# A change to a kernel

A Trainium2 kernel in raw Bass. Each change is traced through the code before it is run; then its result is given, and at the end why.

## The inputs

From the reference program:

~~~python
D_MODEL = 1024
BATCH = 1
SEQ = 512
DEPTH = 1
PLE_DIM = 256
N_HEADS = 8
HEAD_DIM = 64
N_KV_HEADS = 2
HEADS_PER_GROUP = N_HEADS // N_KV_HEADS
L_CMP = 32
D_STRIDE = 16
CMP_HIDDEN = 256
L_SLC = 64
N_SEL = 16
WINDOW = 512
Q_BLOCK = 128
N_BUCKETS = 32
MAX_EXACT = N_BUCKETS // 2
MAX_DISTANCE = 128
D_CONV = D_MODEL // 2
CONV_WIDTH = 31
D_FF = 2816
FFN_CONV_WIDTH = 3
EPS = 1e-6
NEG = -1e30
FORCE = 1e4
N_CONV_IN = 2 * D_CONV
N_Q = N_HEADS * HEAD_DIM
N_KV = 6 * N_KV_HEADS * HEAD_DIM
N_NSA_GATE = 3 * N_HEADS
N_MERGE = 2 * D_MODEL
N_IN = N_CONV_IN + N_Q + N_KV + N_NSA_GATE + N_MERGE
_first_inputs = first_inputs
_narrow_inputs = first_inputs
DEPTH_2 = 2
N_MIXERS = 2
N_HYENA = (DEPTH_2 + 1) // 2
N_RWKV = DEPTH_2 // 2
RMS_EPS = 1e-6
HY_ORDER = 2
HY_N_PROJ = HY_ORDER + 1
HY_SHORT_CONV = 3
HY_EMB = 33
HY_BANDS = (HY_EMB - 1) // 2
HY_FILTER_WIDTH = 64
HY_DECAY_TARGET = 1e-2
HY_FAST_DECAY_PCT = 0.3
HY_SLOW_DECAY_PCT = 1.5
RW_HEAD = 64
RW_DECAY_LORA = 64
def setup_inputs(seed=0):
    out = dict(first_inputs(seed))
    for name, value in second_inputs(seed + 1).items():
        if name != "x":
            out[name + "_2"] = value
    for name, value in third_inputs(seed + 2).items():
        if name != "x":
            out[name + "_3"] = value
    return out
def setup_inputs(seed=0):
    import zlib
    import numpy as np
    out = dict(_drawn_inputs(seed))
    spreads = {}
    factors = {}
    for name, (base, spread) in spreads.items():
        noise = np.random.default_rng([zlib.crc32(name.encode()), seed]).standard_normal(out[name].shape)
        drawn = base * np.exp(spread * noise) if base else spread * noise
        out[name] = jnp.asarray(drawn.astype(out[name].dtype))
    for name, factor in factors.items():
        out[name] = (out[name] * factor).astype(out[name].dtype)
    return out
~~~

## The kernel

This version passes the check below. Parts that the changes do not touch are left out, as marked.

~~~python
from contextlib import ExitStack
import numpy as np
import concourse.bass as bass
from concourse import mybir
ALU = mybir.AluOpType
ACT = mybir.ActivationFunctionType
F32 = mybir.dt.float32
F32R = mybir.dt.float32r
U32 = mybir.dt.uint32
AX = mybir.AxisListType.X
P = 128
SEQ = 512
D = 1024
KT = D // P
JT = SEQ // P
# ... lines 16 to 37 left out
def pairs(eng, count, body):
    if count >= 4:
        with eng.Fori(0, count // 2) as i:
            body(0, i)
            body(1, i)
    else:
        for i in range(count // 2):
            body(0, i)
            body(1, i)
    if count % 2:
        body(0, count // 2)
class Core:
    def __init__(self, nc, aps, layout, ctx):
# ... lines 51 to 57 left out
        self.cols = sb("columns_sb", list(aps["columns"].shape))
        self.const = sb("constants_sb", list(aps["constants"].shape))
        self.banks = ctx.enter_context(nc.psum_tensor("banks", [P, 8, 512], F32))
# ... lines 61 to 66 left out
    def col(self, name, i=0, n=1):
        at = self.layout["columns"][name][0]
        return self.cols[:, bass.ds(i + at, n)] if not isinstance(i, int) else self.cols[:, at + i:at + i + n]
    def con(self, name):
        at, n = self.layout["constants"][name]
        return self.const[:, at:at + n]
# ... lines 73 to 78 left out
    def feed(self, sp, count, used, per=1, base=0):
# ... lines 80 to 85 left out
        if self.first + count + SLOTS > self.total:
            for c in range(count):
                load(c % 2, c // 2)
        else:
            pairs(sp, count, load)
# ... lines 91 to 93 left out
    S = {s: G.nc.alloc_semaphore(f"{name}_{s}") for s in semaphores}
# ... lines 95 to 97 left out
        G.cleared = list(S.values())
# ... lines 99 to 102 left out
def root_spread(pe, G, bank, spread):
    for j in range(JT):
        of = G.roots[:, j:j + 1]
        of = bass.AP(tensor=of.tensor, offset=of.offset, ap=[of.ap[0], [0, P]])
        mm = pe.matmul(G.banks[:, bank, j * P:(j + 1) * P], of, G.con("ident"), start=True, stop=True)
# ... lines 108 to 114 left out
def rms_pe(pe, G, S, sq, bank):
    for k in range(KT):
        pe.wait_ge(S["squared"], k + 1)
        mm = pe.matmul(G.banks[:, bank, :], G.con("ones"), sq[:, k, :], start=(k == 0), stop=(k == KT - 1))
# ... lines 119 to 129 left out
def project(pe, G, p, m, bank, rhs, k_tiles=KT, first_wait=None):
# ... lines 131 to 142 left out
def keep_running(pe, G, bank, count):
    for n in range(count):
        pe.matmul(G.banks[:, bank, 0:448], G.con("ones"), G.const[:, 0:448], start=True, stop=True)
# ... lines 146 to 149 left out
NORM = ("centred", "squared", "square_sums", "gathered", "columns", "var_done", "root_done", "rstd_done", "spread", "scaled", "shifted")
def norm_pe(pe, G, N, sq, gathered, inverse, bank):
    for k in range(KT):
        side = slice(k % 2 * (P // 2), (k % 2 + 1) * (P // 2))
        pe.wait_ge(N["squared"], k + 1)
        mm = pe.matmul(G.banks[side, bank, :], G.con("ones")[:, 0:P // 2], sq[:, k, :], start=(k < 2), stop=(k >= KT - 2))
# ... lines 156 to 158 left out
    for j in range(JT):
        mm = pe.matmul(G.banks[:, bank + 1, j:j + 1], gathered[:, j * P:(j + 1) * P], G.con("ones")[:, 0:1], start=True, stop=True)
    mm.then_inc(N["columns"], 1)
    pe.wait_ge(N["rstd_done"], 1)
    for j in range(JT):
        of = inverse[:, j:j + 1]
        of = bass.AP(tensor=of.tensor, offset=of.offset, ap=[of.ap[0], [0, P]])
        mm = pe.matmul(G.banks[:, bank + 2, j * P:(j + 1) * P], of, G.con("ident"), start=True, stop=True)
# ... lines 167 to 181 left out
def norm_dve(dve, G, N, gathered, inverse, bank):
    dve.wait_ge(N["square_sums"], 2)
    dve.tensor_copy(gathered[:, :], G.banks[:, bank, :]).then_inc(N["gathered"], 1)
    dve.wait_ge(N["columns"], 1)
# ... lines 186 to 192 left out
def feed_forward(G, name, gain, taps, act_func, shift=0, keep=1.0, norms=(), root=False):
# ... lines 194 to 199 left out
    with ExitStack() as ctx:
        S = stage(G, name, ctx, "squared", "square_added", "summed", "mean_done", "root_done", "rstd_done", "x_first", "x_high", "x_split",
                  "piece_high", "piece_split", "rounded", "split", "gate_val", "gate_scaled", "value_scaled", "centre", "tap",
                  "gate_tapped", "value_tapped", "activated", "hidden", "tile_high", "tile_split", "down_used", "down_done", "added",
                  *(f"{n}_{s}" for n in norms for s in NORM), "totalled", "total_summed", "stored",
                  "out_squared", "out_squares_added", "out_sums", "out_mean", "out_root", "out_inverse")
# ... lines 206 to 223 left out
        def pairs_from_one(eng, count, body):
            assert count % 2
            body(0, 0)
            with eng.Fori(0, count // 2) as i:
# ... lines 228 to 261 left out
        def _(pe):
            def up(p, i):
                first = isinstance(i, int) and p == i == 0
                for h in range(2):
# ... lines 266 to 280 left out
                    for m in range(2):
# ... lines 282 to 287 left out
                        if first and gain is not None and m == 1:
                            pe.wait_ge(S["square_added"], KT - 1)
                            pe.matmul(G.banks[:, 7, :], G.con("ones"), square_sum, start=True, stop=True).then_inc(S["summed"], 1)
# ... lines 291 to 316 left out
            if root:
                pe.wait_ge(S["out_squares_added"], KT - 2)
                for j in range(JT):
                    pe.matmul(G.banks[:, 4 + j, 0:1], square_sum[:, j * P:(j + 1) * P], G.con("ones")[:, 0:1], start=True, stop=False)
                pe.wait_ge(S["out_squared"], KT)
                for j in range(JT):
                    mm = pe.matmul(G.banks[:, 4 + j, 0:1], sq[:, 3, j * P:(j + 1) * P], G.con("ones")[:, 0:1], start=False, stop=True)
                mm.then_inc(S["out_sums"], 1)
            if norms:
                pe.wait_ge(S["totalled"], KT - 1)
                pe.matmul(G.banks[:, 4, :], G.con("ones"), square_sum, start=True, stop=True).then_inc(S["total_summed"], 1)
# ... lines 328 to 421 left out
        def _(dve):
# ... lines 423 to 461 left out
            def chunk(p, i):
                for h in range(2):
                    t = 4 * i + 2 * p + h
                    b = 4 * p + 2 * h
                    if conv:
                        for q, free in enumerate((S["gate_scaled"], S["value_scaled"])):
                            dve.wait_ge(S["gate_val"], 2 * t + q + 1)
                            dve.tensor_tensor(up_scaled[:, h, q, :], G.banks[:, b + q, :], rstd[:, :], ALU.mult).then_inc(free, 1)
# ... lines 470 to 536 left out
class Layout:
    def __init__(self):
        self.chunks, self.column_parts, self.columns, self.n_columns = [], [], {}, 0
# ... lines 540 to 559 left out
    def column(self, name, value):
        self.columns[name] = (self.n_columns, value.shape[1])
# ... lines 562 to 627 left out
def front(G, T):
# ... lines 629 to 635 left out
    with ExitStack() as ctx:
        S = stage(G, "front", ctx, *RMS, "x_0", "x_1", "x_2", "x_3", "constants", "columns", "onehot", "looked_up", "rows_done", "stored",
# ... lines 638 to 660 left out
        def _(sp):
            x = G.aps["x"].rearrange("(k p) n -> p k n", p=P)
            sp.dma_start(G.const[:, :], G.aps["constants"]).then_inc(S["constants"], 16)
# ... lines 664 to 667 left out
            sp.dma_start(G.cols[:, :], G.aps["columns"]).then_inc(S["columns"], 16)
# ... lines 669 to 705 left out
        def _(pe):
            pe.wait_ge(S["constants"], 16)
            for k in range(KT):
                pe.wait_ge(S["squared"], k + 1)
                mm = pe.matmul(G.banks[:, 7, :], G.con("ones"), x_squared[:, k, :], start=(k == 0), stop=(k == KT - 1))
# ... lines 711 to 725 left out
            for n in range(16):
# ... lines 727 to 733 left out
                if n == 0:
                    pe.wait_ge(S["columns"], 16)
# ... lines 736 to 782 left out
            for t in range(CT):
                mm = pe.matmul(G.banks[:, MEAN_BANK, :], G.con("ones"), T.conv[:, t, :], start=(t == 0), stop=(t == CT - 1))
# ... lines 785 to 798 left out
            for t in range(CT):
                pe.wait_ge(S["conv_squared"], t + 1)
                mm = pe.matmul(G.banks[:, SQUARE_BANK, :], G.con("ones"), work[:, t, :], start=(t == 0), stop=(t == CT - 1))
# ... lines 802 to 903 left out
        def _(dve):
            dve.memset(T.apad[:, :, 0:TAPS - 1], 0.0).then_inc(S["padded"], 1)
            dve.wait_ge(S["columns"], 16)
# ... lines 907 to 919 left out
            def convolve(first, last):
                for n in range(first, last):
# ... lines 922 to 961 left out
            dve.tensor_scalar(seen, seen, G.con("seen_cmp"), None, ALU.mult).then_inc(S["gates_done"], 1)
# ... lines 963 to 974 left out
def attention(G, T):
# ... lines 976 to 985 left out
    with ExitStack() as ctx:
        S = stage(G, "attn", ctx, "scored", "lowest", "expd", "inverted", "coefficient", "scaled", "turned", "copied", "weighed", "taken",
                  "rounded", "split", "mg_sum", "mg_done")
# ... lines 989 to 1010 left out
        def _(pe):
# ... lines 1012 to 1023 left out
            def turn(n):
                if n:
                    pe.wait_ge(S["copied"], n)
                for g in range(GROUPS):
                    pe.wait_ge(S["scaled"], 2 * n + g + 1)
                    for at in range(0, width(n), P):
                        w = min(P, width(n) - at)
                        mm = pe.transpose(G.banks[0:w, TURN + g, at:at + P], sc[:, n % 2, g, at:at + w], G.con("ident"))
# ... lines 1032 to 1142 left out
        S = stage(G, "mix", ctx, "opened", "attn_done", "gated", "mixed", "mixed_high", "mixed_split",
                  "rounded", "split", "out_done", "added")
# ... lines 1145 to 1258 left out
def head_select():
    gather, spread_out = np.zeros((P, KT, 2 * KT), np.float32), np.zeros((P, KT, P), np.float32)
    for m in range(KT):
        for p in range(P):
            gather[p, m, 2 * m + p // RW_N] = 1.0
            spread_out[2 * m + p // RW_N, m, p] = 1.0
# ... lines 1265 to 1297 left out
def parts_of_spectrum(pe, G, table, q, bank, even_odd, last_free=None):
# ... lines 1299 to 1307 left out
def embedding_and_filters(G, T):
# ... lines 1309 to 1312 left out
    with ExitStack() as ctx:
        S = stage(G, "ple", ctx, "x_first", "x_high", "x_split", "piece_high", "piece_split", "rounded", "split", "squared", "square_added", "summed",
                  "mean_done", "root_done", "rstd_done", "p_loaded", "p_high", "p_split", "gate_sum", "gate_scaled", "gate_done",
                  "embedded", "gated", "added",
                  "small_loaded", "decay_loaded", "layer_sum", "step", "bank_read", "sine_in", "sine_done", "mirrored",
                  "filter_sum", "tapped", "spectra", "even_copied", "joined",
                  "x_squared", "x_added", "x_sums", "x_mean", "x_root", "x_inverse", "x_spread", "x_rstd", "x_normed",
# ... lines 1320 to 1328 left out
        both = lambda of, s, j: T.u_x0[:, of, s * JT + j, :]
# ... lines 1330 to 1390 left out
        def _(pe):
# ... lines 1392 to 1412 left out
            for m in range(2, KT):
# ... lines 1414 to 1421 left out
                if m == 3:
                    pe.wait_ge(S["square_added"], KT - 1)
                    pe.matmul(G.banks[:, 7, :], G.con("ones"), square_sum, start=True, stop=True).then_inc(S["summed"], 1)
# ... lines 1425 to 1455 left out
            def sums(parts, bank, done):
                for j in range(JT):
                    for n, of in enumerate(parts):
                        mm = pe.matmul(G.banks[:, bank, j:j + 1], of[:, j * P:(j + 1) * P], G.con("ones")[:, 0:1],
# ... lines 1460 to 1483 left out
            for j in range(JT):
                of = second[:, 0, j:j + 1]
                of = bass.AP(tensor=of.tensor, offset=of.offset, ap=[of.ap[0], [0, P]])
                mm = pe.matmul(G.banks[:, H_BANK, j * P:(j + 1) * P], of, G.con("ident"), start=True, stop=True)
# ... lines 1488 to 1684 left out
def hyena_projection(G, T):
    nc = G.nc
    U_CHUNKS, X_CHUNKS = 4, 2
    with ExitStack() as ctx:
        S = stage(G, "hyin", ctx, "edges", "tile_sum", "biased", "centre", "left", "right", "product", "rounded", "split")
# ... lines 1690 to 1698 left out
        def landed_half(n):
            columns = slice(n % 2 * 256, n % 2 * 256 + 256)
            return G.chunk(n // 2, KT)[:, :, columns], [w[:, n % 2, :].rearrange("p (k n) -> p k n", k=KT) for w in w_parts]
# ... lines 1702 to 1773 left out
def hyena_convolution(G, T):
    nc = G.nc
    with ExitStack() as ctx:
        S = stage(G, "long", ctx, "turned", "copied", "spectra", "even_copied", "step", "joined", "product",
                  "back", "skipped", "gated", "out_done", "added", "w_high", "w_split", "w_used", "x_high", "x_split")
# ... lines 1779 to 1797 left out
        def _(pe):
            for t in range(KT):
                of = parity(T.uT[:, t, :])
                for s in range(JT):
                    mm = pe.transpose(G.banks[:, t, s * P:(s + 1) * P], of[:, s // 2, s % 2 * P:(s % 2 + 1) * P], G.con("ident"))
# ... lines 1803 to 1954 left out
RW_N = 64
# ... lines 1956 to 1959 left out
RW_GN_EPS = RW_N * 1e-5
DECAY_SCALE = -float(np.exp(-0.5))
FWD, BWD = 0, 1
SPILLED = 7
RESET_TILE = 5
MASKS = (LEVELS - FIRST_LEVEL) * RW_CHUNK + 4 * P + RW_N + RW_CHUNK + SUB + SUB * RW_CHUNK
def scan_masks():
    s, t = np.arange(P)[:, None] % RW_CHUNK, np.arange(RW_CHUNK)[None]
    out = []
    for l in range(FIRST_LEVEL, LEVELS):
        b = 1 << l
        for d in (FWD, BWD):
            opened = np.array([n * 2 * b + d * b + c for n in range(RW_CHUNK // (2 * b)) for c in range(b)])[None]
            out.append((s // (2 * b) == opened // (2 * b)) & ((s // b) % 2 != d))
    for before, upto in ((s < t, s <= t), (s > t, s >= t)):
        before, upto = before.astype(np.float32), upto.astype(np.float32)
# ... lines 1976 to 1982 left out
def lay_rwkv(L, a):
# ... lines 1984 to 1997 left out
    same = np.arange(P)[:, None] // RW_N == np.arange(P)[None] // RW_N
    L.constant("mean64", same.astype(np.float32) / RW_N)
# ... lines 2000 to 2010 left out
def rwkv_projection(G, T):
# ... lines 2012 to 2022 left out
    with ExitStack() as ctx:
        S = stage(G, "rwin", ctx, "root_spread", "root_kept", "h_ready", "neighbours", "edges", "delta", "lerped", "x_high", "x_low", "w_high", "w_low", "used", "summed_up",
                  "evacuated", "lora_in", "lora_used", "out_sum", "out_done", "g2_copied", "select", "raw", "keys_squared", "head_sum",
                  "floored", "rooted", "inverted", "norm_spread", "unit", "share", "mixed", "gained", "x_spilled", "unit_out",
                  "mixed_out", "gained_out", "key_in", "decays_in", "reset_in", "masks_in", "first_share", "first_key", "first_gain", "first_read",
                  "scanned", "opened", "exponents", "inverse_exp", "exps", "prepared", *(f"staged_out_{m}" for m in range(KT)))
# ... lines 2029 to 2171 left out
        def _(act):
# ... lines 2173 to 2230 left out
            for s in range(KT + 1, STEPS):
# ... lines 2232 to 2245 left out
                if s == 2 * KT + 3:
                    act.wait_ge(S["exponents"], 1)
                    act.activation(T.pe_end[:, FWD, :], F[:, RW_CHUNK - 1::RW_CHUNK], ACT.Exp, scale=DECAY_SCALE)
# ... lines 2249 to 2256 left out
        def _(dve):
# ... lines 2258 to 2286 left out
            rows_of = lambda n: T.AR[:, FWD, :, n, :].rearrange("p j (q t) -> p j q t", q=2)
# ... lines 2288 to 2382 left out
def rwkv_scan(G, T):
    nc = G.nc
    HALVES = 2 * KT
# ... lines 2386 to 2391 left out
    with ExitStack() as ctx:
        S = stage(G, "scan", ctx, "v_spilled", "go", *PER, *PER_TURN)
# ... lines 2394 to 2397 left out
        diag = G.sb("scan_diag", [P, 2, N_CHUNKS, RW_N], ctx=ctx)
        phi = G.sb("scan_phi", [P, N_CHUNKS, RW_N], ctx=ctx)
        psi = G.sb("scan_psi", [P, N_CHUNKS, RW_N], ctx=ctx)
# ... lines 2401 to 2412 left out
        state = G.sb("scan_state", [P, 2, N_CHUNKS, RW_N], ctx=ctx)
        block = ctx.enter_context(nc.Block())
        B = lambda d, n: G.banks[:, 4 * d + n, :]
        both = lambda d: G.banks[:, 4 * d:4 * d + 2, :]
# ... lines 2417 to 2421 left out
        eye = masks[:, at_eye:at_eye + RW_N]
        at_sub = at_eye + RW_N
# ... lines 2424 to 2429 left out
        rows = [slice(0, RW_N), slice(RW_N, P)]
# ... lines 2431 to 2462 left out
        def _(pe):
            need = needer(pe)
            def key_rows(u):
# ... lines 2466 to 2472 left out
                for j in range(JT):
                    for p in range(2):
                        for h in range(2):
                            mm = pe.matmul(B(d, 1)[rows[h], (2 * j + p) * RW_N:(2 * j + p + 1) * RW_N],
                                           AR[rows[h], d, j, 0, p * RW_CHUNK:(p + 1) * RW_CHUNK], eye[rows[h]], start=True, stop=True)
                mm.then_inc(S["token_sum"], 1)
            def tail_rows(u):
# ... lines 2480 to 2486 left out
                for n in range(2):
                    for j in range(JT):
                        mm = pe.transpose(B(d, 2 + n)[:, j * P:(j + 1) * P], hat[:, n, j * P:(j + 1) * P], G.con("ident"))
                    mm.then_inc(S["token_sum"], 1)
            def grams(u, w):
# ... lines 2492 to 2502 left out
                for j in range(JT):
                    for p, h in TILES:
                        at = j * P + p * RW_CHUNK
                        mm = pe.matmul(B(d, 2 * w + h)[rows[p], j * P:(j + 1) * P], KB[rows[h], 1 - w, at:at + RW_CHUNK],
# ... lines 2507 to 2509 left out
            def turned(u, l):
# ... lines 2511 to 2516 left out
                for j in range(JT):
                    mm = pe.transpose(B(d, 2)[:, j * P:(j + 1) * P], X[:, j, :, :].rearrange("p h s -> p (h s)"), G.con("ident"))
                mm.then_inc(S["y_sum"], 1)
            def spread_blocks(u):
# ... lines 2521 to 2525 left out
                for n in range(SUB):
                    for p in range(2):
                        mm = pe.matmul(B(1 - u % 2, 0)[rows[p], n * 2 * JT * SUB:(n + 1) * 2 * JT * SUB], pick(n)[rows[p]],
                                       compact[rows[p], :, :].rearrange("p m c -> p (m c)"), start=True, stop=True)
                mm.then_inc(S["spread_sum"], 1)
            def crossed(u, l):
# ... lines 2532 to 2534 left out
                if l == FIRST_LEVEL and d == FWD:
                    pe.wait_ge(S["v_done"], u // 2 + 1)
                    pe.wait_ge(S["bonus_done"], u // 2 + 1)
                for j in range(JT):
                    for p, h in TILES:
                        mm = pe.matmul(B(d, p)[rows[h], j * P:j * P + half], MH[rows[p], d, h, j, 0, :],
                                       opened(X[rows[p], j, h, :], l, d), start=True, stop=True)
                mm.then_inc(S["z_sum"], 1)
            def carried(u, l):
# ... lines 2544 to 2548 left out
                for j in range(JT):
                    for p, h in TILES:
                        mm = pe.matmul(B(d, h)[rows[p], j * P + half:j * P + 2 * half], Y[rows[h], j, p, :], Z[rows[h], p, j, :],
                                       start=True, stop=True)
                mm.then_inc(S["x_sum"], 1)
            def values_carried(u):
# ... lines 2555 to 2559 left out
                for j in range(JT):
                    for p, h in TILES:
                        mm = pe.matmul(B(d, 2 + p)[rows[h], j * RW_N:(j + 1) * RW_N], NG[rows[p], d, h, j, 0, :],
                                       vt[rows[p], i % 2, j, rows[h]], start=True, stop=True)
                mm.then_inc(S["nv_sum"], 1)
            def solved(u):
# ... lines 2566 to 2570 left out
                for j in range(JT):
                    for p, h in TILES:
                        mm = pe.matmul(B(d, h)[rows[p], j * P:(j + 1) * P], Y[rows[h], j, p, :], NA[rows[h], d, j, p, :],
                                       start=True, stop=True)
                        if j == JT - 1 and p == 1:
                            mm.then_inc(S["ua_sum"], 1)
            def transitions(u):
                if not 0 <= u < HALVES:
                    return
                d = u % 2
                need(u, "ua_done", 2)
                pe.sem_inc(S["go"], 1)
                for j in range(JT):
                    for p, h in TILES:
                        pe.matmul(B(d, 2 + p)[rows[h], j * RW_N:(j + 1) * RW_N], UA[rows[p], d, h, j, RW_N:P],
                                  tok[rows[p], d, 1, j, rows[h]], start=True, stop=True)
                    for p, h in TILES:
                        pe.matmul(B(d, 2 + p)[rows[h], 256 + j * RW_N:256 + (j + 1) * RW_N], tok[rows[p], d, 0, j, rows[h]],
                                  vt[rows[p], u // 2 % 2, j, rows[h]], start=True, stop=False, skip_group_check=True)
                    for p, h in TILES:
                        mm = pe.matmul(B(d, 2 + p)[rows[h], 256 + j * RW_N:256 + (j + 1) * RW_N], tok[rows[p], d, 1, j, rows[h]],
                                       UA[rows[p], d, h, j, 0:RW_N], start=False, stop=True, skip_group_check=True)
                        if j == JT - 1 and h == 1:
                            mm.then_inc(S["phi_sum"], 1)
            def within(u):
                if not 0 <= u < HALVES:
                    return
                d = u % 2
                if u + 1 < HALVES:
                    need(u + 1, "spread_done", 1)
                for j in range(JT):
                    for p, h in TILES:
                        pe.matmul(B(d, p)[rows[h], j * RW_CHUNK:(j + 1) * RW_CHUNK], vt[rows[p], u // 2 % 2, j, rows[h]],
                                  NG[rows[p], d, h, j, 1, :], start=True, stop=False, skip_group_check=True)
                    for p, h in TILES:
                        pe.matmul(B(d, p)[rows[h], j * RW_CHUNK:(j + 1) * RW_CHUNK], UA[rows[p], d, h, j, 0:RW_N],
                                  MH[rows[p], d, h, j, 1, :], start=False, stop=True, skip_group_check=True)
                    for p, h in TILES:
                        mm = pe.matmul(B(d, p)[rows[h], 256 + j * RW_CHUNK:256 + (j + 1) * RW_CHUNK], UA[rows[p], d, h, j, RW_N:P],
                                       MH[rows[p], d, h, j, 1, :], start=True, stop=True)
                mm.then_inc(S["own_sum"], 1)
            def state_step(u, n):
                if not 0 <= u < HALVES:
                    return
                d = u % 2
                if n == 1:
                    need(u, "phi_done", 2)
                    need(u, "psi_done", 2)
                else:
                    need(u, "state_done", n - 1)
                pe.sem_inc(S["go"], 1)
                for h in range(2):
                    of = psi[rows[h], order[d][0], :] if n == 1 else state[rows[h], d, n, :]
                    mm = pe.matmul(B(d, 3)[rows[h], n * RW_N:(n + 1) * RW_N], phi[rows[h], order[d][n], :], of, start=True, stop=True)
                mm.then_inc(S["state_sum"], 1)
            def past(u):
                if not 0 <= u < HALVES:
                    return
                d = u % 2
                need(u, "own_done", 1)
                need(u, "read_done", 1)
                need(u, "state_done", N_CHUNKS - 2)
                pe.sem_inc(S["go"], 1)
                for n in range(1, N_CHUNKS):
                    c = order[d][n]
                    for h in range(2):
                        of = psi[rows[h], order[d][0], :] if n == 1 else state[rows[h], d, n, :]
                        mm = pe.matmul(B(d, 0)[rows[h], c * RW_CHUNK:(c + 1) * RW_CHUNK], of,
                                       AR[rows[h], d, c // 2, 1, (c % 2) * RW_CHUNK:(c % 2 + 1) * RW_CHUNK], start=True, stop=True)
                mm.then_inc(S["past_sum"], 1)
            def values(u):
                if not 0 <= u < HALVES or u % 2 == BWD:
                    return
                need(u, "gram_done", 1)
                for j in range(JT):
                    mm = pe.transpose(B(FWD, 0)[:, j * P:(j + 1) * P], ld[:, 4, j * P:(j + 1) * P], G.con("ident"))
                mm.then_inc(S["v_sum"], 1)
            def bonus_sums(u):
                if not 0 <= u < HALVES or u % 2 == BWD:
                    return
# ... lines 2651 to 2678 stand in the diff
                carried(u, 4)
                key_rows(u + 1)
                turned(u, 4)
                crossed(u, 5)
        @block.scalar
        def _(act):
            need = needer(act)
            def decays(u):
                if not 0 <= u < HALVES:
                    return
                d = u % 2
                need(u, "exponents", 1)
                ends = F[:, RW_CHUNK - 1::RW_CHUNK]
                if d == FWD:
                    act.sem_inc(S["edge"], 1)
                else:
                    act.activation(left[:, :, 0:1], ends.rearrange("p (c t) -> p c t", t=1), ACT.Copy).then_inc(S["edge"], 1)
                act.activation(pe_end[:, d, :], ends, ACT.Exp, scale=DECAY_SCALE).then_inc(S["sums_read"], 1)
                act.activation(upto(grown), by_chunk(F), ACT.Exp, scale=DECAY_SCALE)
                need(u, "edge", 1)
                act.activation(by_chunk(inv), by_chunk(F) if d == FWD else ahead(left), ACT.Exp, scale=-DECAY_SCALE).then_inc(S["sums_read"], 1)
                need(u, "sums_read", 2)
                of = upto(left) if d == FWD else left
                act.activation(of, of, ACT.Exp, scale=DECAY_SCALE).then_inc(S["exps"], 1)
            def key_rows(u):
                if not 0 <= u < HALVES:
                    return
                d = u % 2
                need(u, "token_sum", 1)
                act.activation(NA[:, d, :, :, RW_N:P], B(d, 1).rearrange("p (j q k) -> p j q k", j=JT, q=2), ACT.Copy)\
                   .then_inc(S["token_done"], 1)
            def tail_rows(u):
                if not 0 <= u < HALVES:
                    return
                d = u % 2
                for n in range(2):
                    need(u, "token_sum", n + 2)
                    act.activation(tok[:, d, n, :, :], B(d, 2 + n).rearrange("p (j t) -> p j t", j=JT), ACT.Copy)\
                       .then_inc(S["token_done"], 1)
            def decay_diagonals(u):
                if not 0 <= u < HALVES:
                    return
                d = u % 2
                need(u, "sums_read", 1)
                for c in range(N_CHUNKS):
                    ins = act.activation(diag[:, d, c, :], eye, ACT.Copy, scale=pe_end[:, d, c:c + 1])
                ins.then_inc(S["diag_done"], 1)
            def offsets(u):
                if not 0 <= u < HALVES:
                    return
                d = u % 2
                for p in range(2):
                    need(u, "phi_done", p + 1)
                    act.activation(psi[:, p::2, :], B(d, 2 + p)[:, 256:512].rearrange("p (j k) -> p j k", j=JT), ACT.Copy)\
                       .then_inc(S["psi_done"], 1)
            def turned(u, l):
                if not 0 <= u < HALVES:
                    return
                d = u % 2
                need(u, "y_sum", l - FIRST_LEVEL + 2)
                act.activation(Y[:, :, :, :].rearrange("p j q s -> p (j q s)"), B(d, 2), ACT.Copy).then_inc(S["y_done"], 1)
            def values_carried(u):
                if not 0 <= u < HALVES:
                    return
                d = u % 2
                need(u, "nv_sum", 1)
                for p in range(2):
                    ins = act.activation(NA[:, d, :, p, 0:RW_N], B(d, 2 + p)[:, 0:JT * RW_N].rearrange("p (j v) -> p j v", j=JT), ACT.Copy)
                ins.then_inc(S["nv_done"], 1)
            def solved(u):
                if not 0 <= u < HALVES:
                    return
                d = u % 2
                for h in range(2):
                    need(u, "ua_sum", h + 1)
                    act.activation(UA[:, d, h, :, :], B(d, h).rearrange("p (j t) -> p j t", j=JT), ACT.Copy, scale=-1.0)\
                       .then_inc(S["ua_done"], 1)
            def values(u):
                if not 0 <= u < HALVES or u % 2 == BWD:
                    return
                i = u // 2
                act.wait_ge(S["v_sum"], i + 1)
                act.activation(vt[:, i % 2, :, :], B(FWD, 0).rearrange("p (j t) -> p j t", j=JT), ACT.Copy).then_inc(S["v_done"], 1)
            def factors(u):
# ... lines 2763 to 2765 left out
                act.activation(factor[:, :, :, :], B(1 - u % 2, 0).rearrange("p (n m c) -> p n m c", n=SUB, m=2 * JT), ACT.Copy)\
# ... lines 2767 to 2786 left out
        def _(dve):
            need = needer(dve)
            rows_of = lambda d, n: AR[:, d, :, n, :].rearrange("p j (q t) -> p j q t", q=2)
            def bonus_product(u):
                if not 0 <= u < HALVES or u % 2 == BWD:
# ... lines 2792 to 2798 left out
            def summed(u):
# ... lines 2800 to 2802 left out
                if d == FWD and i:
# ... lines 2804 to 2813 left out
            def keys(u):
# ... lines 2815 to 2820 left out
                dve.tensor_tensor(rows_of(d, 0), by_pair(by_chunk(kk)), by_pair(ahead(grown) if d == FWD else upto(left)), ALU.mult)\
# ... lines 2822 to 2827 left out
            def rows_read(u):
# ... lines 2829 to 2833 left out
                dve.tensor_tensor(rows_of(d, 1), by_pair(by_chunk(r)), by_pair(upto(grown) if d == FWD else ahead(left)), ALU.mult)\
                   .then_inc(S["rows_ready"], 1)
            def tails(u):
                if not 0 <= u < HALVES:
                    return
                behind = upto(left) if u % 2 == FWD else ahead(grown)
                dve.tensor_tensor(by_chunk(hat[:, 0, :]), by_chunk(k), behind, ALU.mult)
                dve.tensor_tensor(by_chunk(hat[:, 1, :]), by_chunk(b), behind, ALU.mult).then_inc(S["tails_ready"], 1)
            def masked(u, w):
# ... lines 2843 to 2845 left out
                for h in range(2):
                    need(u, "gram_sum", 2 * w + h + 1)
                    dve.tensor_tensor((MH, NG)[w][:, d, h, :, :, :].rearrange("p j w t -> p j (w t)"),
                                      B(d, 2 * w + h).rearrange("p (j n) -> p j n", j=JT), spread(gram_mask(d, w), JT),
# ... lines 2850 to 2866 left out
            def substituted(u, steps):
# ... lines 2868 to 2872 left out
                for step in steps:
                    k = SUB - 1 - step if d == FWD else step
                    to = slice(0, k) if d == FWD else slice(k + 1, SUB)
# ... lines 2876 to 2908 left out
            def transitions(u):
# ... lines 2910 to 2913 left out
                for p in range(2):
                    need(u, "phi_sum", p + 1)
                    dve.tensor_tensor(phi[:, p::2, :], B(d, 2 + p)[:, 0:256].rearrange("p (j k) -> p j k", j=JT), diag[:, d, p::2, :], ALU.add)\
                       .then_inc(S["phi_done"], 1)
            def written(u):
# ... lines 2919 to 2926 left out
                if d == FWD:
# ... lines 2928 to 2937 left out
            def state_step(u, n):
# ... lines 2939 to 2944 left out
                dve.tensor_tensor(state[:, d, n + 1, :], B(d, 3)[:, n * RW_N:(n + 1) * RW_N], psi[:, order[d][n], :], ALU.add)\
                   .then_inc(S["state_done"], 1)
            def past(u):
# ... lines 2948 to 2952 left out
                span = slice(RW_CHUNK, SEQ) if d == FWD else slice(0, SEQ - RW_CHUNK)
                y = G.hT[:, i, span]
                dve.tensor_tensor(y, y, B(d, 0)[:, span], ALU.add).then_inc(S["past_done"], 1)
            def bonus_times_value(u):
                if not 0 <= u < HALVES or u % 2 == BWD:
# ... lines 2958 to 2960 left out
                dve.scalar_tensor_tensor(out=bonus[:, :], in0=B(FWD, 1), scalar=float(RW_N), in1=v, op0=ALU.mult, op1=ALU.mult)\
# ... lines 2962 to 2995 left out
def rwkv_output(G, T):
# ... lines 2997 to 2999 left out
    with ExitStack() as ctx:
        S = stage(G, "rwout", ctx, "select", "x_loaded", *(f"bonus_in_{s}" for s in range(RING)), "rounded", "split", "mean_sum", "centred",
                  "squared", "var_sum", "floored", "rooted", "inverted", "gate_sum", "gate_copied", "offset", "norm_spread", "scaled",
                  "plus", "gated", "y_high", "y_split", "out_done", "added")
# ... lines 3004 to 3040 left out
        def _(pe):
            for m in range(KT):
                pe.matmul(G.banks[:, m, :], G.con("mean64"), G.hT[:, m, :], start=True, stop=True).then_inc(S["mean_sum"], 1)
# ... lines 3044 to 3109 left out
        def _(dve):
# ... lines 3111 to 3114 left out
            dve.tensor_scalar(inverse[:, :], G.banks[:, 0, :], 1.0 / RW_N, RW_GN_EPS, ALU.mult, ALU.add).then_inc(S["floored"], 1)
# ... lines 3116 to 3239 left out
def mlstm(G, T):
    nc = G.nc
    UNITS = 16
    with ExitStack() as ctx:
        S = stage(G, "mlstm", ctx, "root_spread", "x_scaled", "loaded", "if_sum", "if_done", "magnitude", "exp_done", "log_done", "step", "rows_done",
                  "floor_in", "floor_done", "pairs_sum", "spread_sum", "spread_done", "x_high", "x_split", "rows_zeroed", "rows_rounded", "rows_split",
                  "picked", "edges", "rounded", "split", "used", "biased", "conv_done", "silu_done", "v_sum", "v_done", "o_sum", "o_done",
                  "diag_done", "weights_done", "score_sum", "weighed", "den_sum", "num_sum", "inverted", "y_done", "mean_done", "centred",
                  "squared", "rooted", "var_in", "gated", "turned", "head_done")
# ... lines 3249 to 3252 left out
        wif = G.con("w_if")
# ... lines 3254 to 3291 left out
        def _(pe):
            def columns(h, s, units=range(4)):
# ... lines 3294 to 3326 left out
            def turn(h):
                pe.wait_ge(S["gated"], 4 * h + 4)
                for k in range(MT_):
                    for j in range(JT):
                        mm = pe.transpose(G.banks[:, 4 + k, j * P:(j + 1) * P], y[:, j, k * P:(k + 1) * P], G.con("ident"))
# ... lines 3332 to 3341 left out
            columns(0, 0)
            columns(0, 1, range(2))
# ... lines 3344 to 3350 left out
            for j in range(JT):
                for i in range(j + 1):
                    q = pair(i, j)
                    pe.transpose(G.banks[:, 3, 4 * q:4 * q + 4], gt[:, j, i * P:(i + 1) * P], G.con("ident")[0:M_HEADS, 0:M_HEADS])
            pe.wait_ge(S["floor_done"], 1)
            for j in range(JT):
                q = N_PAIRS + j
                mm = pe.transpose(G.banks[:, 3, 4 * q:4 * q + 4], fl[:, j * P:(j + 1) * P], G.con("ident")[0:M_HEADS, 0:M_HEADS])
            mm.then_inc(S["pairs_sum"], 1)
            for h in range(M_HEADS):
                columns(h, 1, range(4) if h else range(2, 4))
# ... lines 3362 to 3375 left out
                for j in range(JT):
                    for a in range(j + 1):
                        mm = pe.matmul(G.banks[:, 0, j:j + 1], E[:, a, j * P:(j + 1) * P], G.con("ones")[:, 0:1],
# ... lines 3379 to 3384 left out
                if h < M_HEADS - 1:
                    columns(h + 1, 0)
                    turn(h)
            columns(M_HEADS, 0, range(2))
            turn(M_HEADS - 1)
            columns(M_HEADS, 0, range(2, HGRN_DONE))
        @block.scalar
        def _(act):
            def columns(h, s):
# ... lines 3394 to 3421 left out
            columns(0, 0)
# ... lines 3423 to 3431 left out
            for h in range(M_HEADS):
                silu(h, 0)
                columns(h, 1)
# ... lines 3435 to 3458 left out
                if h < M_HEADS - 1:
                    columns(h + 1, 0)
# ... lines 3461 to 3553 left out
def hgrn(G, T):
# ... lines 3555 to 3568 left out
    with ExitStack() as ctx:
        S = stage(G, "hgrn", ctx, "loaded", "go", "rounded", "split", "used", "gate_stored_0", "gate_stored_1", *PER)
# ... lines 3571 to 3582 left out
        bank = lambda l, e: G.banks[:, 2 * e + (l + 1) % 2, :]
# ... lines 3584 to 3622 left out
        def _(pe):
# ... lines 3624 to 3631 left out
            def columns(i, c, m, bank):
# ... lines 3633 to 3640 left out
            def norm_sums(i, n):
# ... lines 3642 to 3644 left out
                for e in range(2):
                    need("o_squared", 2 * n + e + 1)
                    for j in range(JT):
                        mm = pe.matmul(G.banks[:, 6, JT * e + j:JT * e + j + 1], sq[:, e, tiles[j]], G.con("ones")[:, 0:1], start=True, stop=True)
                mm.then_inc(S["sq_sum"], 1)
            def norm_spread(i, n, e, bank):
# ... lines 3651 to 3653 left out
                for j in range(JT):
                    of = inverse[:, JT * e + j:JT * e + j + 1]
                    of = bass.AP(tensor=of.tensor, offset=of.offset, ap=[of.ap[0], [0, P]])
                    mm = pe.matmul(G.banks[:, bank, tiles[j]], of, G.con("ident"), start=True, stop=True)
                mm.then_inc(S["spread_sum"], 1)
            pe.sem_inc(S["used"], HGRN_DONE)
            for i in range(2):
                need = needer(pe, i)
                for m in range(1 if i else HGRN_DONE, 4):
                    columns(i, 0, m, m)
# ... lines 3664 to 3666 left out
                for m in range(4):
                    columns(i, 1, m, 4 + m)
# ... lines 3669 to 3719 left out
                columns(i + 1, 0, 0, 0)
# ... lines 3721 to 3772 left out
        def _(dve):
            dve.sem_inc(S["turn_done"], 1)
            dve.wait_ge(S["loaded"], 16)
            for i in range(2):
# ... lines 3777 to 3799 left out
                for n in range(2):
                    for l in range(ALL + 1):
# ... lines 3802 to 3809 left out
                        for e in range(2):
# ... lines 3811 to 3826 left out
                            if l == 0:
                                if n:
                                    need("o_sum", 2 * (n - 1) + e + 1)
                                dve.tensor_tensor(diagonal(e), bank(-1, e).rearrange("p (j t) -> p j t", j=JT),
                                                  spread(G.con("ident"), JT), ALU.mult).then_inc(S["level_done"], 1)
# ... lines 3832 to 3844 left out
def gated_merge(G, T):
# ... lines 3846 to 3853 left out
    with ExitStack() as ctx:
        S = stage(G, "merge", ctx, "gates_in", "restored", "rounded", "split", "used", "tile_high", "tile_split", "gate_done", "branch_done", "mixed", "added",
                  "totalled", "total_summed")
# ... lines 3857 to 3885 left out
        def _(pe):
# ... lines 3887 to 3931 left out
            pe.matmul(G.banks[:, 0, :], G.con("ones"), total, start=True, stop=True).then_inc(S["total_summed"], 1)
# ... lines 3933 to 4005 left out
        G = Core(nc, aps, layout, ctx)
# ... lines 4007 to 4009 left out
def host_arrays(a):
# ... lines 4011 to 4014 left out
    L.constant("ones", np.ones((P, P), np.float32))
# ... lines 4016 to 4018 left out
    arrays = {"weights": np.stack(L.chunks), "columns": np.concatenate(L.column_parts, 1),
              "constants": np.concatenate(L.constant_parts, 1), "x": a["x"][0].T, "pT": a["p"][0, 0].T,
              "buckets": bucket_rows(), **second_extra(), **third_extra(third)}
    return {n: np.ascontiguousarray(v) for n, v in arrays.items()}, {"columns": L.columns, "constants": L.constants}
# ... lines 4023 to 4032 left out
~~~

## The check

Each version is built for the chip and then run in the instruction-level simulator with its race detector on. The run must end, and the outputs must be finite and agree with the reference within bounds. A version can fail by a data race, a semaphore race, a deadlock, NaN or inf, wrong values, a read of memory that it has not written, or a refusal by the build. The simulator fills memory that was never written with NaN and refuses most reads of bytes that still belong to an earlier tile. The race detector takes semaphore waits and drains, with what follows from them, as order. Queue order serves between TensorE's matmuls and transposes, except in the row-tile case below; on another engine it does not order a compute instruction's write after an earlier compute instruction's read, whatever the distance. It also counts as data races, when nothing orders them, two engines on one PSUM bank and 32-partition quadrant, reads included; two matmuls from different row tiles of one tiling mode into one bank and quadrant; and two Pool instructions in which different Q7 cores both read or both write the same 16 partitions, the cores being counted from each operand's start partition. A wait on an engine's compute instruction covers its earlier compute instructions. Most reads of SBUF or PSUM bytes last written under another tensor's name are refused, padding included.

## Change 1, to the kernel above

~~~diff
--- before.py
+++ after.py
@@ -2651,28 +2651,60 @@
                 need(u, "gram_done", 2)
                 pe.wait_ge(S["bonus_in"], u // 2 + 1)
                 pe.matmul(B(FWD, 1), G.con("mean64"), bonus[:, :], start=True, stop=True).then_inc(S["bonus_sum"], 1)
+            def unread(u, columns, count=1):
+                if u < 0:
+                    return
+                free = B(u % 2, 0) if u < HALVES else B(FWD, 1)
+                out = free.rearrange("p (j n) -> p j n", j=JT)[:, 0:columns // RW_N, RW_N:P]
+                of = G.const[:, 0:columns].rearrange("p (j n) -> p j n", n=RW_N)
+                for n in range(count):
+                    pe.matmul(out, G.con("ones"), of, start=True, stop=True)
             for u in range(-1, HALVES + 1):
+                last = u == HALVES
                 grams(u, 0)
                 carried(u - 1, 5)
                 tail_rows(u)
                 values(u)
+                if last:
+                    unread(u, 128)
                 turned(u - 1, 5)
+                if last:
+                    unread(u, 256)
                 solved(u - 1)
                 grams(u, 1)
                 spread_blocks(u)
+                if last:
+                    unread(u, 256, 2)
                 transitions(u - 1)
                 values_carried(u)
                 bonus_sums(u)
+                if u == 0 or last or u % 2 == BWD:
+                    unread(u, 256, 4 if u == 0 else 2)
+                else:
+                    unread(u, 128)
                 state_step(u - 1, 1)
                 within(u - 1)
+                if last:
+                    unread(u, 128)
                 state_step(u - 1, 2)
                 turned(u, 2)
+                if last:
+                    unread(u, 128)
                 state_step(u - 1, 3)
+                if u % 2 == FWD:
+                    unread(u, 128)
                 crossed(u, 3)
+                if last or u % 2 == BWD:
+                    unread(u, 128)
                 state_step(u - 1, 4)
                 carried(u, 3)
+                if last:
+                    unread(u, 128)
                 state_step(u - 1, 5)
+                unread(u, 128)
                 turned(u, 3)
+                if last:
+                    unread(u, 128)
                 state_step(u - 1, 6)
                 crossed(u, 4)
                 past(u - 1)
~~~

### Trace

1. The diff, hunk by hunk.
   - New helper `unread(u, columns, count)`: PE matmuls of `G.con("ones")` by `G.const[:, 0:columns]`, all 128 partitions. They go into `B(u % 2, 0)` when u < HALVES, else `B(FWD, 1)`, at columns `RW_N:P` of the first `columns // RW_N` groups. It has no wait and no increment.
   - `last = u == HALVES` is added.
   - On the last trip only, calls follow `values`, `turned(u-1, 5)`, `spread_blocks`, `within`, `turned(u, 2)`, `carried(u, 3)` and `turned(u, 3)`.
   - After `bonus_sums(u)` there is a call on every trip, with 256 or 128 columns.
   - After `state_step(u-1, 3)` there is a call on FWD trips.
   - After `crossed(u, 3)` there is a call on the last or BWD trips.
   - After `state_step(u-1, 5)` there is a call on every trip.

2. Shapes and operands. JT = 4, so a 512-column bank becomes [128, 4, 128]. For columns = 256 the slice is [128, 4, 64], and `of` is [128, 4, 64]. For 128 both are [128, 2, 64]. Each has at most 256 columns in one bank. The moving and stationary operands are constants in SBUF, written in `front`; the kernel already uses `G.const[:, 0:448]` this way in `keep_running`. The output is fp32 PSUM written by TensorE. Nothing here is illegal.

3. Trip u = -1. `if u < 0: return` closes every call.

4. Do the new writes destroy data in `B(d, 0)`? The level products `crossed` and `carried` write `j * P:j * P + half` and `j * P + half:j * P + 2 * half`. The line defining `half` is left out. The transpose of `X[:, j, :, :].rearrange("p h s -> p (h s)")` fills 128 partitions, so s runs over 64. `opened` selects one side of a block pair, as `scan_masks` shows with (RW_CHUNK // 2b) * b = 32 indices. That gives half = 32, and the two products occupy columns 0:64 of each group. The helper's 64:128 then misses their bytes, which explains its name. Byte overlap with the level products is not the fault.

5. The call behind `bonus_sums(u)` at u = 0, d = FWD. `values(0)` has transposed into all 512 columns of `B(FWD, 0)`, and ACT reads them in `vt[:, i % 2, :, :], B(FWD, 0)...` with `v_done`. Can `unread(0, 256, 4)` overwrite columns 64:128 before that copy? `values_carried(0)` is issued earlier on PE and reads `vt`, so its wait would have to cover `v_done`. Its opening lines 2555 to 2559 are left out, so this cannot be confirmed on the printed text. The explicit `pe.wait_ge(S["v_done"], u // 2 + 1)` is in `crossed`, which comes later. No verdict rests on this place.

6. The call behind `crossed(u, 3)`, first taken at u = 1, d = BWD. `crossed` writes `B(d, p)[rows[h], ...]`, and `TILES` supplies p and h. With p = 0 this is `B(1, 0)`, bank 4, in row halves 0:64 and 64:128. It ends with `mm.then_inc(S["z_sum"], 1)`. The next product reads `Z[rows[h], p, j, :]` from SBUF, so some engine other than PE must evacuate bank 4 after `z_sum`; TensorE cannot read PSUM. The next PE instruction is `unread(1, 128)`, a write over all partitions of bank 4, with no wait. The evacuation starts on `z_sum`, and nothing makes the new matmul follow it.

7. The call behind `state_step(u-1, 5)`, first taken at u = 0, d = FWD.
   - `carried(0, 3)` writes `B(0, h)[rows[p], j * P + half:...]` for h = 0 and 1, so bank 0 is among its outputs, and it posts `mm.then_inc(S["x_sum"], 1)`.
   - `last` is false.
   - `state_step(-1, 5)` returns at `if not 0 <= u < HALVES`, emitting no wait.
   - `unread(0, 128)` therefore follows at once and writes bank 0, all four quadrants.
   - `turned(0, 3)`, which transposes the updated `X` and must wait for its evacuation, stands only after the new matmul.

   Could an earlier wait already cover the X evacuation? That read depends on this `x_sum`, which `carried(0, 3)` has only just produced, so no wait issued before or within `carried` can cover it.

8. Does the column difference save step 7? The Trainium skill's PSUM page says that a TensorE write and another engine's read in the same bank and 32-partition quadrant collide even at disjoint columns, and that the hardware does not arbitrate. The check counts such pairs as data races. PE's queue order relates `carried` and `unread` to each other but says nothing of the reader. The pair is unordered.

9. A middle trip, u = 5 (BWD). `state_step(4, 5)` waits for `state_done` 4 of unit 4. The DVE instruction that satisfies it answers a `state_step` product issued before `carried(5, 3)`. It need not follow the evacuation of `x_sum`; the DVE loop order is left out. Even if it covered that read here, trip 0 has no such wait.

10. Last trip, u = 16. The target is `B(FWD, 1)`, bank 1. `grams(16, ...)`, `crossed(16, ...)` and `carried(16, ...)` have no unit to work on, and unit 15 works in banks 4 to 7, so bank 1 is mostly idle. The earlier reader of bank 1, `bonus[:, :], in0=B(FWD, 1)`, belongs to unit 14. These fillers look far safer than those of trips 0 to 15.

11. Other failures. The helper touches no semaphore, so it creates no wait cycle and no ambiguous count. The constants are finite. Every write has `start=True`. It clears the bank's bits, but an open accumulation in `B(d, 0)` is not seen at these points, since `within` opens and closes its groups in the other direction's banks.

12. Weighing. The filler behind `carried(0, 3)` writes bank 0 while the evacuation released by `x_sum` reads the same bank, with no wait between them. The filler behind `crossed(1, 3)` repeats this in bank 4. Both follow from program structure, whatever the timing. The forecast is a PSUM bank conflict reported as a data race.

Verdict before the run: it fails with a data race (chance of passing: 6 in 100).

### Result

The version failed with a data race.

~~~text
PsumBankConflict: PSUM bank conflict (core 0): DVE READ(banks) and the earlier PE WRITE(banks) both use PSUM bank 0, partitions 0-31, and nothing orders them: the earlier instruction is PE instruction #7045 and engine DVE is only synchronized with PE instructions through #7044.
Prior Instruction I-12404 :  PE Matmult out=[dt.float32@banks_set+64:[[4096, 128], [128, 2], [1, 64]]] in=[dt.float32@constants_sb_set:[[449, 128], [1, 128]], dt.float32@constants_sb_set+128:[[449, 128], [1, 128]]] start_tensor_calc=True stop_tensor_calc=True tile_size=(128, 128) tile_position=(0, 0) 
Current Instruction I-19352 : DVE TensorTensor wait:S[scan_x_sum]>=1 out=[dt.float32@scan_X_set:[[512, 128], [16, 32], [1, 8]]] in=[dt.float32@scan_X_set:[[512, 128], [16, 32], [1, 8]], dt.float32@banks_set+32:[[4096, 128], [128, 4], [512, 2], [1, 32]]] op=AluOpType.add  update:S[scan_x_done]++1
~~~

## Trying a fix

Step 7 found it: PE #7045 is `unread(0, 128)` after `state_step(u - 1, 5)`; the DVE add, released by `scan_x_sum` and covering PE through #7044, reads bank 0. Step 6 names the twin. Level fillers need a bank with no pending reader: `B(d, 3)` after `turned(u, 2)`.

~~~diff
--- before.py
+++ after.py
@@ -2652,8 +2652,8 @@
                 pe.wait_ge(S["bonus_in"], u // 2 + 1)
                 pe.matmul(B(FWD, 1), G.con("mean64"), bonus[:, :], start=True, stop=True).then_inc(S["bonus_sum"], 1)
-            def unread(u, columns, count=1):
+            def unread(u, columns, count=1, bank=3):
                 if u < 0:
                     return
-                free = B(u % 2, 0) if u < HALVES else B(FWD, 1)
+                free = B(u % 2, bank)
                 out = free.rearrange("p (j n) -> p j n", j=JT)[:, 0:columns // RW_N, RW_N:P]
                 of = G.const[:, 0:columns].rearrange("p (j n) -> p j n", n=RW_N)
@@ -2680,7 +2680,7 @@
                 bonus_sums(u)
                 if u == 0 or last or u % 2 == BWD:
-                    unread(u, 256, 4 if u == 0 else 2)
+                    unread(u, 256, 4 if u == 0 else 2, 3 if last else 0)
                 else:
-                    unread(u, 128)
+                    unread(u, 128, bank=0)
                 state_step(u - 1, 1)
                 within(u - 1)
~~~

`turned(u, 2)` overwrites `B(d, 2)`, so PE already follows ACT's `nv_done`, which covers `B(d, 3)` too; that bank then idles until `transitions(u)`. On the last trip, `past(14)` has waited for the final `state_done`. The fillers behind `bonus_sums` keep `B(d, 0)`, since `values_carried` has just filled bank 3. Their risk is a bank 4 reader on BWD trips in left-out lines; `vt` and `NG` being ready makes that unlikely. Chance of passing: 88 in 100.

The patched version passed the check.

The run confirms the patched placement in the check; it was not run on a chip. This is a cure: the level fillers leave the bank under evacuation, with no new wait and no filler dropped. That PE already follows `nv_done` was inferred, since the waits in `turned` are left out. The fillers behind `bonus_sums` stay in `B(d, 0)` on every trip but the last, where they too go to `B(FWD, 3)`; no run tested one hunk alone.

## Why change 1 failed

A filler without a wait needs a bank whose earlier readers and writers on other engines PE already follows and whose later ones follow the filler, as by a wait for it or for a PE compute instruction behind it; the check's stated rule and the PSUM page count bank and quadrant, so disjoint columns do not help. Before the change, `turned(0, 3)` came next and wrote `B(0, 2)`; bank 0 was written again only in `crossed(0, 4)`, behind it. By the PSUM page, overlap on a chip would mean `PSUM_COLLISION` and mostly wrong data for the reader (not run).

The trace in hindsight. Steps 7 and 8 decided it. Step 4 inferred `half` = 32 with its line left out; the message's read at +32 of width 32 agrees. Step 5's place keeps bank 0 in the patched version, which passed; its wait stays unseen. Step 6's pair behind `crossed(1, 3)` was not reported, and its reader's lines are left out; in the patched version that filler writes `B(1, 3)`. Step 9's DVE order also stays unseen. Step 10's last trip was not what the message reported; the patch moves its fillers to `B(FWD, 3)`. Step 10 also names too few readers of bank 1: ACT's `solved` reads `B(d, h)` there for unit 14 after the bonus product does.

To carry over. When filler matmuls without waits are put into PSUM, check each one for a read or write by another engine in that bank and quadrant that nothing orders with it, even at other columns, including first trips where neighbouring calls return without waiting.
